# A change to a kernel

A Trainium2 kernel in raw Bass. Each change is traced through the code before it is run; then its result is given, and at the end why.

## The inputs

From the reference program:

~~~python
D_MODEL = 2048
BATCH = 1
SEQ = 256
DEPTH = 2
CHUNK = 64
Q_BLOCK = 128
N_MIXERS = 2
MLA_HEADS = 16
Q_LORA = 512
KV_LORA = 512
NOPE_DIM = 128
ROPE_DIM = 64
V_DIM = 128
ROPE_THETA = 10000.0
SB_HEADS = 16
SB_HEAD_DIM = D_MODEL // SB_HEADS
N_MEM = 256
MEM_HEADS = 4
MEM_HEAD_DIM = 128
D_FF = 5632
CONV_W = 3
EPS = 1e-6
N_A = (DEPTH + 1) // 2
N_B = DEPTH // 2
kernel_name = "hybrid_mla_stickbreaking_convffn_trunk"
_drawn_inputs = setup_inputs
def setup_inputs(seed: int = 0) -> dict:
    key = jax.random.key(seed)
    ks = jax.random.split(key, 24)
    f32 = jnp.float32
    def w(k, shape, fan_in):
        return jax.random.normal(k, shape, f32) * (fan_in ** -0.5)
    def gain(k, shape):
        return 1.0 + 0.01 * jax.random.normal(k, shape, f32)
    D = D_MODEL
    return {
        "x": jax.random.normal(ks[0], (BATCH, SEQ, D), f32),
        "mem": jax.random.normal(ks[1], (BATCH, N_MEM, D), f32),
        "positions": jnp.broadcast_to(jnp.arange(SEQ, dtype=jnp.int32), (BATCH, SEQ)),
        "norm_mix": gain(ks[2], (DEPTH, D)),
        "norm_mem_q": gain(ks[3], (DEPTH, D)),
        "norm_mem_kv": gain(ks[4], (DEPTH, D)),
        "norm_ffn": gain(ks[5], (DEPTH, D)),
        "norm_final": gain(ks[6], (D,)),
        "mla_w_down": w(ks[7], (N_A, D, Q_LORA + KV_LORA + ROPE_DIM), D),
        "mla_q_norm": gain(ks[8], (N_A, Q_LORA)),
        "mla_w_uq": w(ks[9], (N_A, Q_LORA, MLA_HEADS * (NOPE_DIM + ROPE_DIM)), Q_LORA),
        "mla_kv_norm": gain(ks[10], (N_A, KV_LORA)),
        "mla_w_ukv": w(ks[11], (N_A, KV_LORA, MLA_HEADS * (NOPE_DIM + V_DIM)), KV_LORA),
        "mla_w_o": w(ks[12], (N_A, MLA_HEADS * V_DIM, D), MLA_HEADS * V_DIM),
        "sb_w_qkv": w(ks[13], (N_B, D, 3 * SB_HEADS * SB_HEAD_DIM), D),
        "sb_w_o": w(ks[14], (N_B, SB_HEADS * SB_HEAD_DIM, D), SB_HEADS * SB_HEAD_DIM),
        "mem_w_q": w(ks[15], (DEPTH, D, MEM_HEADS * MEM_HEAD_DIM), D),
        "mem_w_kv": w(ks[16], (DEPTH, D, 2 * MEM_HEADS * MEM_HEAD_DIM), D),
        "mem_w_o": w(ks[17], (DEPTH, MEM_HEADS * MEM_HEAD_DIM, D), MEM_HEADS * MEM_HEAD_DIM),
        "ffn_w_in": w(ks[18], (DEPTH, D, 2 * D_FF), D),
        "ffn_conv_w": w(ks[19], (DEPTH, CONV_W, 2 * D_FF), CONV_W),
        "ffn_conv_b": 0.02 * jax.random.normal(ks[20], (DEPTH, 2 * D_FF), f32),
        "ffn_w_out": w(ks[21], (DEPTH, D_FF, D), D_FF),
    }
def setup_inputs(seed=0):
    import zlib
    import numpy as np
    out = dict(_drawn_inputs(seed))
    spreads = {}
    factors = {'norm_mix': 8.0,
     'norm_mem_q': 8.0,
     'norm_mem_kv': 8.0,
     'norm_ffn': 5.396,
     'norm_final': 5.573,
     'mla_q_norm': 8.0,
     'mla_kv_norm': 8.0,
     'ffn_conv_b': 2.817}
    for name, (base, spread) in spreads.items():
        noise = np.random.default_rng([zlib.crc32(name.encode()), seed]).standard_normal(out[name].shape)
        drawn = base * np.exp(spread * noise) if base else spread * noise
        out[name] = __import__('jax').numpy.asarray(drawn.astype(out[name].dtype))
    for name, factor in factors.items():
        out[name] = (out[name] * factor).astype(out[name].dtype)
    return out
~~~

## The kernel

This version passes the check below. Parts that the changes do not touch are left out, as marked.

~~~python
import math
from contextlib import ExitStack
import numpy as np
import concourse.bass as bass
from concourse import mybir
D_MODEL, TOK, DEPTH = 2048, 256, 2
HEADS, HEAD_DIM, ROPE = 16, 128, 64
LORA = 512
MEM_HEADS = 4
D_FF = 5632
EPS = 1e-6
THETA = 10000.0
CHUNK = 64
P = 128
KT = D_MODEL // P
LT = LORA // P
FT = D_FF // P
GROUPS = FT // 4
TWO = 2
UNIT = 1024
RING = 4
AHEAD = RING - 1
PAIRS = HEADS // 2
BIG = -1.0e30
NORMS = ["mix0", "memq0", "memkv0", "ffn0", "mix1", "memq1", "memkv1", "ffn1", "final"]
GAIN = {n: i * KT for i, n in enumerate(NORMS)}
GAIN["cq"] = len(NORMS) * KT
GAIN["ckv"] = GAIN["cq"] + LT
CONV = GAIN["ckv"] + LT
# ... lines 30 to 37 stand in the diff
        plan[name] = tuple(at)
        length[name] = units
        for _ in range(units):
            at[1] += chunks
            chunk_end.append(at[1])
        at[0] += units
        at[2] += 0 if in_one_part(name) else tiles
    for layer in range(DEPTH):
# ... lines 46 to 54 left out
        else:
            for p in range(PAIRS):
                phase(f"sq{p}", 4, 2, 2)
                phase(f"sk{p}", 4, 2, 2)
                phase(f"sv{p}", 4, 2, 0)
        phase(f"memk{layer}", 8, 4, 4)
        for g in range(4):
            phase(f"wo{layer}_{g}", 8, 4, 4)
# ... lines 63 to 66 left out
        for g in range(GROUPS):
            phase(f"gate{layer}_{g}", 8, 4, 4)
            phase(f"up{layer}_{g}", 8, 4, 4)
        for g in range(4):
            phase(f"out{layer}_{g}", FT // 2, 4, 4)
    plan["end"] = tuple(at)
    return plan, length, chunk_end
PLAN, PLAN_UNITS, CHUNK_END = stream_plan()
# ... lines 75 to 77 left out
    return next(c for c, (lo, hi) in enumerate(X_LOTS) if lo <= n < hi)
EARLY = {0: [("A", 0), ("A", 1)], 1: [("B", 0), ("A", 2)], 2: [("B", 1), ("A", 3)], 3: [("B", 2), ("B", 3)]}
EARLIER = {0: [("A", 0), ("A", 1), ("B", 0)], 1: [("A", 2), ("A", 3), ("B", 1)], 2: [("B", 2), ("B", 3)]}
SHORT = {0: [("A", 0), ("A", 1), ("B", 0), ("B", 1)], 1: [("A", 2), ("A", 3), ("B", 2), ("B", 3)]}
FFN_STEPS = {0: [("take", 0)], 1: [("taps", 0), ("take", 1)], 2: [("finish", 0), ("taps", 1)],
             3: [("finish", 1), ("take", 2)], 4: [("taps", 2), ("take", 3)], 5: [("finish", 2), ("taps", 3)],
             6: [("finish", 3)]}
COLUMN_NORMS = ("ckv", "memkv0", "mix1", "memkv1")
class At:
    def __init__(self, it=None, units=0, chunks=0, tiles=0, heads=0, products=0):
        self.it, self.units, self.chunks, self.tiles, self.heads, self.products = it, units, chunks, tiles, heads, products
    def _add(self, base, step):
        return base if self.it is None or step == 0 else self.it * step + base
    def unit(self, n): return self._add(n, self.units)
# ... lines 92 to 98 left out
HERE = At()
def build(nc, stream, x_in, mem_in, pos_in, cols_in, mats_in, masks_in, out):
# ... lines 101 to 103 left out
    with ctx:
        def sb(name, shape, dt=f32):
            return ctx.enter_context(nc.sbuf_tensor(name, shape, dt))
        def sem(name):
            return ctx.enter_context(nc.semaphore(name))
# ... lines 109 to 111 left out
        x = sb("x", [P, KT, TOK])
        h = sb("h", [P, KT, 2 * TOK], f32r)
        act_at = nc.sbuf_base
        act = sb("act", [P, FT, 2 * TOK], f32r)
        HEAD_END = HEADS + 2 * LT
        attn = nc.alloc_sbuf_tensor_at("attn", [P, (FT - HEAD_END) * 2 * TOK], f32, offset=act_at + HEAD_END * 2 * TOK * 4)
        used = [0]
        def part(n):
            used[0] += n
            assert used[0] <= (FT - HEAD_END) * 2 * TOK
# ... lines 122 to 146 left out
        low = sb("low", [P, 2, TOK])
# ... lines 148 to 156 left out
        rstd_x = sb("rstd_x", [P, TOK + 2])
        rstd_m = sb("rstd_m", [P, TOK + 2])
        acc = sb("acc", [P, TOK])
        sq = sb("sq", [P, TOK])
# ... lines 161 to 169 left out
        chunks_done = sem("chunks_done")
        low_copied = sem("low_copied")
        tile_summed = sem("tile_summed")
# ... lines 173 to 208 left out
        conv_ready = sem("conv_ready")
        conv_step = sem("conv_step")
        conv_done = sem("conv_done")
        gate_ready = sem("gate_ready")
        prod_ready = sem("prod_ready")
        prod_hi, prod_lo = sem("prod_hi"), sem("prod_lo")
        pads_zero = sem("pads_zero")
        final_gained = sem("final_gained")
        last_squared = sem("last_squared")
        y_ready, y_pool = sem("y_ready"), sem("y_pool")
        y_stored, y_pool_stored = sem("y_stored"), sem("y_pool_stored")
        block = ctx.enter_context(nc.Block())
        NORM = {n: i for i, n in enumerate(
            ["mix0", "cq", "ckv", "memkv0", "memq0", "ffn0", "mix1", "memkv1", "memq1", "ffn1", "final"])}
        OP0, n_op = {}, 0
        for name in ("mix0", "cq", "ckv", "memkv0", "memq0", "memv0", "ffn0", "mix1", "memkv1", "memq1", "memv1", "ffn1"):
            OP0[name] = n_op
            n_op += LT if name in ("cq", "ckv") else KT // 2 if name.startswith("memv") else KT
        X0 = {"memq0": 0, "ffn0": KT, "mix1": 2 * KT, "memq1": 3 * KT, "ffn1": 4 * KT, "final": 5 * KT}
# ... lines 228 to 232 left out
        FFN_TILES = 2 * FT
        def norm_width(norm):
            return TOK + 2 if norm in COLUMN_NORMS else TOK
        def half(g):
            return 0 if g % 2 else 4
        EARLY_MEMORY = {(0, 2): (0,), (0, 3): (1, 2), (1, 0): (3,), (1, 1): (4,), (1, 2): (5,), (1, 3): (6, 7)}
        def kept_memory(layer, k):
            first = k < KT // 2
# ... lines 241 to 245 left out
        def chunk_of(phase, unit, j):
            v = PLAN[phase][0] + unit
            before = CHUNK_END[v - 1] if v else 0
            return before + j + 1
        def last_squares(n):
            return (low, tot)[(n - KT + 4) // 2][:, n % 2, :]
# ... lines 252 to 258 left out
        def _(sp):
# ... lines 260 to 271 left out
            for n in range(POOL_TILES, KT, 2):
                sp.wait_ge(y_ready, n - POOL_TILES + 2)
                sp.dma_start(out[n:n + 2, :, :].rearrange("t p n -> p t n"), y_tiles(n)).then_inc(y_stored, 16)
            sp.wait_ge(y_stored, 16 * (KT - POOL_TILES) // 2)
            sp.wait_ge(y_pool_stored, 16 * POOL_TILES // 2)
        @block.gpsimd
        def _(pool):
# ... lines 279 to 283 left out
            def sum_squares(norm, n, count, tile):
# ... lines 285 to 289 left out
                step(nc.gpsimd.tensor_tensor(sq[:, :], tile, tile, ALU.mult))
                if n < count - 1:
                    step(nc.gpsimd.tensor_tensor(acc[:, :], acc[:, :], sq[:, :], ALU.add))
                else:
                    nc.gpsimd.tensor_tensor(acc[:, :], acc[:, :], sq[:, :], ALU.add).then_inc(squares_summed, 1)
            def load_mem(c):
                pool.dma_start(mem_ring[:, c % 2, :, :], mem_in[4 * c:4 * c + 4, :, :].rearrange("t p n -> p t n")).then_inc(mem_landed[c % 2], 16)
            def x_norm(norm, count=KT):
# ... lines 298 to 300 left out
            def mem_norm(layer):
                norm = f"memkv{layer}"
                for c in range(4):
                    pool.wait_ge(mem_landed[c % 2], 16 * mem_loads(layer, 4 * c, False))
                    for t in range(4):
                        sum_squares(norm, 4 * c + t, KT, mem_ring[:, c % 2, t, :])
# ... lines 307 to 309 left out
            for n in range(KT):
                pool.wait_ge(x_landed[x_lot(n)], 16)
                sum_squares("mix0", n, KT, x[:, n, :])
# ... lines 313 to 324 left out
            pool.wait_ge(prod_lo, FT)
# ... lines 326 to 331 left out
            x_norm("final", KT - 4)
            pool.wait_ge(rstd_ready, NORM["final"] + 1)
            for n in range(POOL_TILES):
                pool.wait_ge(final_gained, n + 1)
                nc.gpsimd.tensor_tensor(y_tile(n), tmp[:, n * TOK:(n + 1) * TOK], rstd_x[:, 0:TOK], ALU.mult).then_inc(y_pool, 1)
        @block.scalar
        def _(a):
            def split(v, at=HERE):
                if v >= N_UNITS:
                    return
                s = v % RING
                a.wait_ge(w_in[s], at.ring(16 * (v // RING + 1)))
                if v >= RING:
                    a.wait_ge(chunks_done, at.chunk(CHUNK_END[v - RING]))
                nc.scalar.activation(w_hi[:, s, :], w_raw[:, s, :], ACT.Copy).then_inc(hi_split, 1)
            def take_low(t, bank, chunk, at=HERE):
                a.wait_ge(chunks_done, at.chunk(chunk))
                if t >= 2:
                    a.wait_ge(tile_summed, at.tile(t - 1))
                nc.scalar.activation(low[:, t % 2, :], banks[bank][:, TOK:2 * TOK], ACT.Copy).then_inc(low_copied, 1)
# ... lines 352 to 359 left out
            def x_hi(norm, n):
                a.wait_ge(x_ready, X0[norm] + n + 1)
                if norm != "final":
                    operand_hi(h[:, n, 0:TOK], x[:, n, :], GAIN[norm] + n)
                elif n < POOL_TILES:
                    nc.scalar.activation(tmp[:, n * TOK:(n + 1) * TOK], x[:, n, :], ACT.Identity,
                                         scale=cols[:, GAIN[norm] + n:GAIN[norm] + n + 1], bias=0.0).then_inc(final_gained, 1)
                elif n >= KT - 4:
                    nc.scalar.activation(last_squares(n), x[:, n, :], ACT.Square).then_inc(last_squared, 1)
            def residual_side(phase, norm, g, bank0, places):
                _, _, t0 = PLAN[phase]
# ... lines 371 to 377 stand in the diff
                        else:
                            x_hi(norm, 4 * g + j)
                return side
            def exps(s, segs, scale, bank, at=HERE, to=probs, behind=0):
# ... lines 382 to 398 left out
            a.dma_start(cols[:, 0:KT], cols_in[:, 0:KT]).then_inc(gain_landed, 16)
            a.preload_act_table_set("natural_log_exp_and_others")
            a.wait_ge(gain_landed, 16)
            for v in range(AHEAD):
# ... lines 403 to 405 left out
                split(v)
            v0 = PLAN["cq"][0]
            for l in range(8):
                split(v0 + l + AHEAD)
                if l == 2:
                    a.dma_start(rope_a.bitcast(i32), pos_in).then_inc(pos_landed, 16)
                    a.dma_start(mats[:, :, :], mats_in).then_inc(consts_landed, 16)
                    a.dma_start(cols[:, KT:N_COLS], cols_in[:, KT:N_COLS]).then_inc(consts_landed, 16)
                    a.dma_start(masks[:, :], masks_in).then_inc(consts_landed, 16)
                for n in (2 * l + 6, 2 * l + 7):
                    if n < KT:
# ... lines 417 to 419 left out
            v0, _, t0 = PLAN["ckv"]
            for l in range(8):
                split(v0 + l + AHEAD)
                if l == 0:
                    root("mix0", rstd_x[:, :])
# ... lines 425 to 434 left out
            for l in range(2):
                split(v0 + l + AHEAD)
# ... lines 437 to 442 left out
            def mla_stage(p, at, attend):
# ... lines 444 to 447 left out
                def early_memory(i):
                    if at is HERE:
                        for k in EARLY_MEMORY.get((p, i), ()):
                            mem_hi(0, k)
                split(v0 + AHEAD, at)
                early_memory(0)
                split(v0 + 1 + AHEAD, at)
# ... lines 455 to 459 left out
                split(v0 + 2 + AHEAD, at)
# ... lines 461 to 464 left out
                split(v0 + 3 + AHEAD, at)
# ... lines 466 to 535 left out
            def projections(layer):
                norm = f"memq{layer}"
                for g in range(4):
                    phase = f"wo{layer}_{g}"
                    v0 = PLAN[phase][0]
                    side = residual_side(f"wo{layer}_{g - 1}", norm, g - 1, half(g - 1), EARLY) if g else None
                    for l in range(8):
                        split(v0 + l + AHEAD)
                        if g == 0 and l == 0:
                            root(f"memkv{layer}", rstd_m[:, :])
                        if g == 0 and l < 4:
                            take_low(PLAN[f"memk{layer}"][2] + l, l, chunk_of(f"memk{layer}", 7, l))
                        if side:
                            side(l)
                v0 = PLAN[f"memq{layer}"][0]
                again = [k for k in range(KT) if kept_memory(layer, k)[2]]
                side = residual_side(f"wo{layer}_3", norm, 3, half(3), EARLY)
                for l in range(8):
                    split(v0 + l + AHEAD)
                    side(l)
# ... lines 556 to 559 left out
                for l in range(8):
                    split(PLAN[f"memv{layer}"][0] + l + AHEAD)
                    if l == 0:
                        root(norm, rstd_x[:, :])
# ... lines 564 to 569 left out
                split(PLAN[f"memo{layer}_0"][0] + AHEAD)
                for i in range(MEM_HEADS):
                    head_hi(o0 + i, act[:, i, 0:TOK], half(4) + 3 - i % 2)
                split(PLAN[f"memo{layer}_0"][0] + 1 + AHEAD)
                for g in range(1, 4):
                    side = residual_side(f"memo{layer}_{g - 1}", f"ffn{layer}", g - 1, half(g), SHORT)
                    for l in range(2):
                        split(PLAN[f"memo{layer}_{g}"][0] + l + AHEAD)
                        side(l)
            def ffn(layer):
                last_norm = "mix1" if layer == 0 else "final"
                c0 = CONV + layer * 4 * FFN_TILES
                n0 = layer * FFN_TILES
                p0 = layer * FT
# ... lines 584 to 588 left out
                def tile_side(is_up, g, at, it):
                    phase = f"{'up' if is_up else 'gate'}{layer}_{g}"
                    t0 = PLAN[phase][2]
                    first = n0 + 8 * g + 4 * is_up
                    def linear(j):
                        n = first + j
                        a.wait_ge(u_ready, at.tile(n + 1))
                        nc.scalar.activation(conv[:, j % 2, :], u_ext[:, j % 2, 2:TOK + 2], ACT.Identity,
                                             scale=conv_col(2, 4 * g + j + is_up * FT, it),
                                             bias=conv_col(3, 4 * g + j + is_up * FT, it)).then_inc(conv_ready, 1)
# ... lines 599 to 608 left out
                    def take(j):
                        take_low(t0 + j, half(1 + is_up) + j, chunk_of(phase, 7, j), at)
                    steps = {"take": take, "taps": linear, "finish": finish}
                    def side(l):
                        for kind, j in FFN_STEPS.get(l, ()):
                            steps[kind](j)
                    return side
                def stage(phase, n_units, side, at=HERE):
                    for l in range(n_units):
                        split(PLAN[phase][0] + l + AHEAD, at)
                        side(l)
                stage(f"gate{layer}_0", 8, residual_side(f"memo{layer}_3", f"ffn{layer}", 3, half(4), EARLY))
                root(f"ffn{layer}", rstd_x[:, :])
                a.preload_act_table_set("silu_and_others")
                with a.Fori(0, (GROUPS - 1) // TWO) as it:
                    at = At(it, units=TWO * 16, chunks=TWO * 64, tiles=TWO * 8, products=TWO * 4)
                    for g in range(TWO):
                        stage(f"up{layer}_{g}", 8, tile_side(0, g, at, it), at)
                        stage(f"gate{layer}_{g + 1}", 8, tile_side(1, g, at, it), at)
                stage(f"up{layer}_{GROUPS - 1}", 8, tile_side(0, GROUPS - 1, HERE, None))
# ... lines 629 to 635 stand in the diff
            mla_stage(1, HERE, True)
            with a.Fori(0, PAIRS // 2 - 1) as it:
                at = At(it, units=8, chunks=14, tiles=10, heads=4)
                mla_stage(2, at, True)
# ... lines 640 to 643 left out
            stick_stage(0, HERE, residual_side("out0_3", "mix1", 3, half(4), EARLIER), False)
# ... lines 645 to 652 left out
            side = residual_side("out1_3", "final", 3, half(4), EARLY)
            for l in range(4):
                side(l)
            root("final", rstd_x[:, :])
# ... lines 657 to 660 left out
        def _(dve):
            def split(v, at=HERE):
                if v >= N_UNITS:
                    return
                s = v % RING
                dve.wait_ge(hi_split, at.unit(v + 1))
                nc.vector.tensor_tensor(w_lo[:, s, :], w_raw[:, s, :], w_hi[:, s, :], ALU.subtract).then_inc(lo_split, 1)
            def take_sum(t, bank, at=HERE):
                dve.wait_ge(low_copied, at.tile(t + 1))
# ... lines 670 to 675 stand in the diff
            def times_rstd(dst, src, rstd, scale=None):
                if scale is None:
                    return nc.vector.tensor_tensor(dst, src, rstd[:, 0:TOK], ALU.mult)
                return nc.vector.scalar_tensor_tensor(dst, src, scale, rstd[:, 0:TOK], ALU.mult, ALU.mult)
# ... lines 680 to 682 left out
            def x_lo(norm, n):
                if norm != "final":
                    operand_lo(h[:, n, TOK:2 * TOK], x[:, n, :], GAIN[norm] + n, h[:, n, 0:TOK], OP0[norm] + n)
            def find_rstd(norm, dst, bank, ratio=1.0):
                i, w = NORM[norm], norm_width(norm)
                v, t, dst = norm_v[:, 0:w], norm_t[:, 0:w], dst[:, 0:w]
                dve.wait_ge(stat_done, i + 1)
                nc.vector.tensor_scalar(v, banks[bank][:, 0:w], ratio, EPS, ALU.mult, ALU.add).then_inc(mean_ready, 1)
                dve.wait_ge(root_ready, i + 1)
                nc.vector.scalar_tensor_tensor(t, dst, -0.5, dst, ALU.mult, ALU.mult).then_inc(newton, 1)
                dve.wait_ge(newton, 2 * i + 1)
                nc.vector.tensor_tensor(t, t, v, ALU.mult).then_inc(newton, 1)
                dve.wait_ge(newton, 2 * i + 2)
                nc.vector.scalar_tensor_tensor(dst, t, 1.5, dst, ALU.add, ALU.mult).then_inc(rstd_ready, 1)
                dve.wait_ge(rstd_ready, i + 1)
            def residual_side(phase, norm, g, bank0, places):
                t0 = PLAN[phase][2]
                def side(l, kinds="AB"):
                    for kind, j in places.get(l, ()):
                        n = 4 * g + j
# ... lines 703 to 709 stand in the diff
                            nc.vector.tensor_tensor(x[:, n, :], x[:, n, :], total_tile, ALU.add).then_inc(x_ready, 1)
                        elif norm != "final":
                            x_lo(norm, 4 * g + j)
                return side
            def store_v(dst, bank0, width, rstd, phase, unit, at=HERE, col=0):
                dve.wait_ge(chunks_done, at.chunk(chunk_of(phase, unit, 1)))
                for t in range(2):
                    ins = nc.vector.tensor_scalar(dst(t), banks[bank0 + t][:, col:col + width], rstd[:, TOK + t:TOK + t + 1], None, ALU.mult)
# ... lines 718 to 745 left out
            def rope_angle():
# ... lines 747 to 754 left out
                link(nc.vector.tensor_scalar(rope_a, rope_b, 1.0 / turn, shift, ALU.mult, ALU.add))
                link(nc.vector.tensor_scalar(rope_a, rope_a, shift, None, ALU.subtract))
                link(nc.vector.scalar_tensor_tensor(rope_b, rope_a, -part1, rope_b, ALU.mult, ALU.add))
                link(nc.vector.scalar_tensor_tensor(rope_b, rope_a, -part2, rope_b, ALU.mult, ALU.add))
                link(nc.vector.scalar_tensor_tensor(rope_b, rope_a, -part3, rope_b, ALU.mult, ALU.add))
                nc.vector.tensor_scalar(rope_a, rope_b, math.pi * (1 - 1e-7), -math.pi * (1 - 1e-7), ALU.min, ALU.max).then_inc(angle_ready, 1)
            def rope_cos():
                dve.wait_ge(trig_ready, 1)
                link(nc.vector.tensor_tensor(cos, cos, cos, ALU.mult))
                link(nc.vector.tensor_scalar(cos, cos, -2.0, 1.0, ALU.mult, ALU.add))
            def rotate(n, dsts, bank, at=HERE):
# ... lines 766 to 769 left out
                for rows, dst in dsts:
                    ins = nc.vector.tensor_tensor(dst, rope_b[rows, :], q_rot[rows, :], ALU.add)
# ... lines 772 to 776 left out
            for v in range(AHEAD):
                for n in (2 * v, 2 * v + 1):
                    first_lo(n)
                split(v)
            for l in range(8):
                split(PLAN["cq"][0] + l + AHEAD)
                for n in (2 * l + 6, 2 * l + 7):
                    if n < KT:
                        first_lo(n)
            dve.wait_ge(consts_landed, 48)
            for l in range(8):
                split(PLAN["ckv"][0] + l + AHEAD)
                if l == 0:
                    find_rstd("mix0", rstd_x[:, :], 7)
                if l < 4:
                    times_rstd(latent[:, l, :], whole("cq", 7, l, l), rstd_x).then_inc(latent_ready, 1)
# ... lines 793 to 799 left out
            for l in range(2):
                split(PLAN["krope"][0] + l + AHEAD)
                for n in (2 * l, 2 * l + 1):
                    times_rstd(latent[:, LT + n, :], whole("ckv", 7, n, 4 + n), rstd_x).then_inc(latent_ready, 1)
# ... lines 804 to 810 left out
            def mla_stage(p, at, attend):
# ... lines 812 to 819 left out
                if p == 0:
                    times_rstd(rope_a, whole("krope", 1, 0, 2), rstd_x).then_inc(rope_in, 1)
                split(v0 + AHEAD, at)
                early_memory(0)
                if attend:
                    row_tops(s, SEGS, SOFT, 4, at)
                    times_rstd(rope_a, whole(f"r{p}", 0, 0, 7, at), rstd_q).then_inc(rope_in, 1)
                split(v0 + 1 + AHEAD, at)
                early_memory(1)
                if p == 0:
# ... lines 830 to 832 left out
                    times_rstd(rope_a, whole("r0", 0, 0, 4), rstd_q).then_inc(rope_in, 1)
# ... lines 834 to 837 left out
                times_rstd(q_sb[:, e, 0, :], whole(f"q{p}", 0, 0, qb, at), rstd_q).then_inc(scaled, 1)
                if attend:
                    row_tops(s + 1, SEGS, SOFT, 4, at)
                times_rstd(q_sb[:, e, 1, :], whole(f"q{p}", 0, 1, qb + 1, at), rstd_q).then_inc(scaled, 1)
# ... lines 842 to 849 left out
                for j in range(2):
                    times_rstd(k_sb[:, e, j, :], whole(f"k{p}", 0, j, kb + j, at), rstd_kv).then_inc(scaled, 1)
# ... lines 852 to 861 left out
            def stick_softplus(b, at):
                dve.wait_ge(stick_act, at.product(4 * b + 3))
                nc.vector.scalar_tensor_tensor(sb_sp, banks[STICK_Z][:, 0:384], 0.0, sb_w, ALU.max, ALU.add).then_inc(stick_sp, 1)
                dve.wait_ge(sp_hi_ready, at.head(b + 1))
                nc.vector.tensor_tensor(sp_lo, sb_sp, sp_hi, ALU.subtract).then_inc(sp_split, 1)
            def stick_stage(p, at, side, attend):
# ... lines 868 to 871 left out
                for l in range(12):
# ... lines 873 to 876 left out
                    if l in (4, 5):
                        j = l - 4
                        times_rstd(q_sb[:, e, j, :], take_sum(PLAN[f"sq{p}"][2] + j, qb + j, at), rstd_x, 1.0 / math.sqrt(HEAD_DIM)).then_inc(scaled, 1)
                    if l in (8, 9):
                        j = l - 8
                        times_rstd(k_sb[:, e, j, :], take_sum(PLAN[f"sk{p}"][2] + j, kb + j, at), rstd_x).then_inc(scaled, 1)
# ... lines 883 to 913 left out
            def projections(layer):
                norm = f"memq{layer}"
                for g in range(4):
                    side = residual_side(f"wo{layer}_{g - 1}", norm, g - 1, half(g - 1), EARLY) if g else None
                    for l in range(8):
# ... lines 919 to 921 left out
                        if g == 0 and l < 4:
                            times_rstd(mem_k[:, l, :], take_sum(PLAN[f"memk{layer}"][2] + l, l), rstd_m).then_inc(scaled, 1)
                        if side:
                            side(l)
                side = residual_side(f"wo{layer}_3", norm, 3, half(3), EARLY)
                again = [k for k in range(KT) if kept_memory(layer, k)[2]]
                for l in range(8):
                    split(PLAN[f"memq{layer}"][0] + l + AHEAD)
                    side(l)
# ... lines 931 to 934 left out
                for l in range(8):
# ... lines 936 to 938 left out
                    split(PLAN[f"memv{layer}"][0] + l + AHEAD)
                    if l == 0:
                        find_rstd(norm, rstd_x[:, :], half(3) + 3)
                    if l < 2:
                        for j in (2 * l, 2 * l + 1):
                            times_rstd(q_sb[:, j // 2, j % 2, :], whole(f"memq{layer}", 7, j, half(4) + j), rstd_x).then_inc(scaled, 1)
# ... lines 945 to 949 left out
                for i in range(MEM_HEADS):
                    head_lo(o0 + i, act[:, i, TOK:2 * TOK], act[:, i, 0:TOK], half(4) + 3 - i % 2)
                    if i == 1:
                        split(PLAN[f"memo{layer}_0"][0] + AHEAD)
                split(PLAN[f"memo{layer}_0"][0] + 1 + AHEAD)
                for g in range(1, 4):
                    side = residual_side(f"memo{layer}_{g - 1}", f"ffn{layer}", g - 1, half(g), SHORT)
                    for l in range(2):
                        side(l, "A")
                        split(PLAN[f"memo{layer}_{g}"][0] + l + AHEAD)
                        side(l, "B")
            def ffn(layer):
                last_norm = "mix1" if layer == 0 else "final"
                c0 = CONV + layer * 4 * FFN_TILES
                n0, p0 = layer * FFN_TILES, layer * FT
# ... lines 965 to 969 left out
                def tile_side(is_up, g, at, it):
                    t0 = PLAN[f"{'up' if is_up else 'gate'}{layer}_{g}"][2]
                    first = n0 + 8 * g + 4 * is_up
                    def taps(j):
                        n, c = first + j, 4 * g + j + is_up * FT
                        dve.wait_ge(conv_ready, at.tile(n + 1))
                        nc.vector.scalar_tensor_tensor(conv[:, j % 2, :], u_ext[:, j % 2, 1:TOK + 1], conv_col(1, c, it),
                                                       conv[:, j % 2, :], ALU.mult, ALU.add).then_inc(conv_step, 1)
                        dve.wait_ge(conv_step, at.tile(n + 1))
                        nc.vector.scalar_tensor_tensor(conv[:, j % 2, :], u_ext[:, j % 2, 0:TOK], conv_col(0, c, it),
                                                       conv[:, j % 2, :], ALU.mult, ALU.add).then_inc(conv_done, 1)
# ... lines 981 to 993 left out
                    def take(j):
                        times_rstd(u_ext[:, j % 2, 2:TOK + 2], take_sum(t0 + j, half(1 + is_up) + j, at), rstd_x).then_inc(u_ready, 1)
                    steps = {"take": take, "taps": taps, "finish": finish}
                    def side(l):
                        for kind, j in FFN_STEPS.get(l, ()):
                            steps[kind](j)
                    return side
                def stage(phase, n_units, side, at=HERE):
                    for l in range(n_units):
                        split(PLAN[phase][0] + l + AHEAD, at)
                        side(l)
                stage(f"gate{layer}_0", 8, residual_side(f"memo{layer}_3", f"ffn{layer}", 3, half(4), EARLY))
                find_rstd(f"ffn{layer}", rstd_x[:, :], half(4) + 3)
                nc.vector.memset(u_ext[:, :, 0:2], 0.0).then_inc(pads_zero, 1)
                dve.wait_ge(pads_zero, layer + 1)
                with dve.Fori(0, (GROUPS - 1) // TWO) as it:
                    at = At(it, units=TWO * 16, chunks=TWO * 64, tiles=TWO * 8, products=TWO * 4)
                    for g in range(TWO):
                        stage(f"up{layer}_{g}", 8, tile_side(0, g, at, it), at)
                        stage(f"gate{layer}_{g + 1}", 8, tile_side(1, g, at, it), at)
# ... lines 1014 to 1020 stand in the diff
            mla_stage(1, HERE, True)
            with dve.Fori(0, PAIRS // 2 - 1) as it:
                at = At(it, units=8, chunks=14, tiles=10, heads=4)
                mla_stage(2, at, True)
# ... lines 1025 to 1028 left out
            stick_stage(0, HERE, residual_side("out0_3", "mix1", 3, half(4), EARLIER), False)
# ... lines 1030 to 1032 left out
                stick_stage(2, at, no_side, True)
                stick_stage(3, at, no_side, True)
            memory(1, stick_tail(), {})
            projections(1)
            ffn(1)
            side = residual_side("out1_3", "final", 3, half(4), EARLY)
            for l in range(4):
                side(l)
            find_rstd("final", rstd_x[:, :], half(3) + 3)
            for n in range(POOL_TILES, KT):
                nc.vector.scalar_tensor_tensor(y_tile(n), x[:, n, :], cols[:, GAIN["final"] + n:GAIN["final"] + n + 1],
                                               rstd_x[:, 0:TOK], ALU.mult, ALU.mult).then_inc(y_ready, 1)
        @block.tensor
        def _(pe):
            mm = nc.tensor.matmul
            def unit(v, ks, width, bank_of, operand, first, last, free=None, at=HERE, parts=2):
                s = v % RING
                pe.wait_ge(lo_split, at.unit(v + 1))
                for j in range(width // P):
                    if first and free:
                        free(j)
                    bank = banks[bank_of(j)]
                    for i, k in enumerate(ks):
                        c = i * width + j * P
                        a = operand(k)
                        if parts == 2:
                            mm(bank[:, :], w_hi[:, s, c:c + P], a, start=first and i == 0, stop=False)
                        else:
                            mm(bank[:, 0:TOK], w_hi[:, s, c:c + P], a[:, 0:TOK], start=first and i == 0, stop=False)
                            mm(bank[:, 0:TOK], w_hi[:, s, c:c + P], a[:, TOK:2 * TOK], start=False, stop=False)
                    for i, k in enumerate(ks):
                        c = i * width + j * P
                        a = operand(k)
                        ins = mm(bank[:, 0:TOK], w_lo[:, s, c:c + P], a[:, 0:TOK], start=False, stop=last and i == len(ks) - 1)
                    ins.then_inc(chunks_done, 1)
            def token_unit(v, ks, width, bank0, operand, first, last, free=None, at=HERE):
                s = v % RING
                pe.wait_ge(lo_split, at.unit(v + 1))
                if first and free:
                    free()
                for t in range(2):
                    bank = banks[bank0 + t][:, 0:width]
                    for i, k in enumerate(ks):
                        a = operand(k)
# ... lines 1077 to 1083 left out
            def from_act(k): return act[:, k, :]
            def from_cq(k): return act[:, HEADS + k, :]
            def from_ckv(k): return act[:, HEADS + LT + k, :]
            def stat(norm, bank, more=()):
                pe.wait_ge(squares_summed, NORM[norm] + 1)
                b = banks[bank]
                ins = mm(b[:, 0:TOK], ONES_MEAN, acc[:, :], start=True, stop=not more)
                for i, tile in enumerate(more):
                    pe.wait_ge(last_squared, i + 1)
                    ins = mm(b[:, 0:TOK], ONES_MEAN, tile, start=False, stop=i == len(more) - 1)
                if norm in COLUMN_NORMS:
                    for t in range(2):
                        ins = mm(b[:, TOK + t:TOK + t + 1], acc[:, t * P:(t + 1) * P], ONES_MEAN[:, 0:1], start=False, stop=True, skip_group_check=True)
                ins.then_inc(stat_done, 1)
            def summed(t, at=HERE):
                pe.wait_ge(tile_summed, at.tile(t + 1))
            def group(phase, ks_total, bank0, operand, free, ready=None, after=None, at=HERE, parts=2):
                v0 = PLAN[phase][0]
                n = ks_total // 2
# ... lines 1103 to 1109 stand in the diff
                return lambda k: pe.wait_ge(op_lo, OP0[norm] + k + 1)
            def mla_scores(s, e, i, at):
                b = banks[4]
                if s:
# ... lines 1114 to 1127 left out
            def weigh_values(o, bank, v_of, first, second, cols2, ready, at=HERE, behind=0):
                ready()
# ... lines 1130 to 1141 left out
            def mla_stage(p, at, attend):
# ... lines 1143 to 1154 left out
                unit(v0, latents, P, lambda j: 7 if p else 4, from_cq, True, True, free_r, at, 1)
# ... lines 1156 to 1159 left out
                def free_q(j):
                    if p:
                        pe.wait_ge(scaled, at.scaled(4 * p + j - 1))
                    elif j == 1:
                        pe.wait_ge(mean_ready, NORM["cq"] + 1)
                unit(v0 + 1, latents, 2 * P, lambda j: qb + j, from_cq, True, True, free_q, at, 1)
                if p == 0:
                    rot(0, 5)
                    stat("ckv", 6)
# ... lines 1169 to 1173 left out
                def free_k(j):
                    if p:
                        pe.wait_ge(v_stored, at.pair(p))
                    elif j == 0:
# ... lines 1178 to 1180 left out
                unit(v0 + 2, latents, 2 * P, lambda j: kb + j, from_ckv, True, True, free_k, at, 1)
# ... lines 1182 to 1229 left out
            def stick_stage(p, at, attend):
# ... lines 1231 to 1245 left out
                for l in range(12):
# ... lines 1247 to 1256 left out
                    if p == 0 and l == 3:
                        pe.wait_ge(x_ready, X0["mix1"] + KT)
# ... lines 1259 to 1276 left out
            def memory(layer, tail, free_low, v_count):
                v0 = PLAN[f"memk{layer}"][0]
                def free(j):
# ... lines 1280 to 1290 left out
                stat(f"memkv{layer}", half(0) + 3)
            def memo_taken(layer, g):
                return lambda j: pe.wait_ge(x_ready, X0[f"ffn{layer}"] + 4 * g + j + 1)
            def projections(layer):
                mem_t = PLAN[f"memk{layer}"][2]
                o_first = O0[f"mix{layer}"]
                for g in range(4):
                    t0 = PLAN[f"wo{layer}_{g}"][2]
                    def free(j, g=g, t0=t0):
# ... lines 1300 to 1304 left out
                        elif g == 1:
                            summed(mem_t + j)
                        else:
                            summed(t0 + j - 8)
                    def heads_ready(k):
                        pe.wait_ge(o_lo, o_first + k + 1)
                    group(f"wo{layer}_{g}", HEADS, half(g), from_act, free, heads_ready if g == 0 else None)
                t2, t3 = PLAN[f"wo{layer}_2"][2], PLAN[f"wo{layer}_3"][2]
                def query_stat(l):
                    if l == 7:
                        summed(t3 + 3)
                        stat(f"memq{layer}", half(3) + 3)
                group(f"memq{layer}", KT, half(4), from_h, lambda j: summed(t2 + j), norm_ready(f"memq{layer}"), query_stat, parts=1)
# ... lines 1318 to 1339 left out
                for l in range(8):
# ... lines 1341 to 1343 left out
                    token_unit(v0 + l, (2 * l, 2 * l + 1), 4 * P, half(3), lambda k: kept_memory(layer, k)[1], l == 0, l == 7,
                               lambda: summed(t3 + 1))
                    for piece, i in beside.get(l, ()):
# ... lines 1347 to 1349 left out
                def free_first(j):
                    if j == 0:
                        pe.wait_ge(v_stored, values_stored + 2)
                    elif j == 3:
# ... lines 1354 to 1356 left out
                unit(v0, (0, 1), 4 * P, lambda j: half(5) + j, from_act, True, False, free_first, parts=1)
                pe.wait_ge(o_lo, o0 + MEM_HEADS)
                unit(v0 + 1, (2, 3), 4 * P, lambda j: half(5) + j, from_act, False, True, parts=1)
                for g in range(1, 4):
                    group(f"memo{layer}_{g}", MEM_HEADS, half(g + 1), from_act,
                          memo_taken(layer, g - 2) if g > 1 else None, parts=1)
            def ffn(layer):
                def free_of(phase):
                    t0 = PLAN[phase][2]
                    return lambda j, at=HERE: summed(t0 + j - 8, at)
                def ffn_stat(l):
                    if l == 6:
                        memo_taken(layer, 3)(3)
                        stat(f"ffn{layer}", half(4) + 3)
                group(f"gate{layer}_0", KT, half(1), from_h, memo_taken(layer, 2), norm_ready(f"ffn{layer}"), ffn_stat)
                pe.wait_ge(mean_ready, NORM[f"ffn{layer}"] + 1)
                with pe.Fori(0, (GROUPS - 1) // TWO) as it:
                    at = At(it, units=TWO * 16, chunks=TWO * 64, tiles=TWO * 8, products=TWO * 4)
                    for g in range(TWO):
                        free_up, free_gate = free_of(f"up{layer}_{g}"), free_of(f"gate{layer}_{g + 1}")
                        group(f"up{layer}_{g}", KT, half(2), from_h, lambda j: free_up(j, at), at=at)
                        group(f"gate{layer}_{g + 1}", KT, half(1), from_h, lambda j: free_gate(j, at), at=at)
                group(f"up{layer}_{GROUPS - 1}", KT, half(2), from_h, free_of(f"up{layer}_{GROUPS - 1}"))
                for g in range(4):
                    ready = (lambda k: pe.wait_ge(prod_lo, layer * FT + k + 1)) if g == 0 else None
                    group(f"out{layer}_{g}", FT, half(g + 1), from_act, free_of(f"out{layer}_{g}"), ready,
                          parts=1 if in_one_part(f"out{layer}_{g}") else 2)
            group("cq", KT, 0, from_h, None, norm_ready("mix0"), parts=1)
            pe.wait_ge(consts_landed, 48)
            stat("mix0", 7)
            def free_ckv(j):
                if j == 3:
                    pe.wait_ge(mean_ready, 1)
            group("ckv", KT, 4, from_h, free_ckv, parts=1)
            v0 = PLAN["krope"][0]
            stat("cq", 1)
            for l in range(2):
                unit(v0 + l, tuple(range(8 * l, 8 * l + 8)), P, lambda j: 2, from_h, l == 0, l == 1,
                     lambda j: pe.wait_ge(latent_ready, 3), parts=1)
# ... lines 1396 to 1406 left out
            with pe.Fori(0, PAIRS // 2 - 1) as it:
                at = At(it, units=24, chunks=48, tiles=8, heads=4, products=16)
                stick_stage(2, at, True)
                stick_stage(3, at, True)
            memory(1, stick_tail(), lambda j: summed(PLAN[f"sk{PAIRS - 1}"][2] + j), V0["mix1"] + PAIRS)
            projections(1)
            ffn(1)
            summed(PLAN["out1_2"][2] + 3)
            stat("final", half(3) + 3, [last_squares(n) for n in range(KT - 4, KT)])
def units_of(w, ks, n0, width):
    tiles = w.shape[0] // P
    w = w.reshape(tiles // ks, ks, P, w.shape[1])[:, :, :, n0:n0 + width]
    return w.transpose(0, 2, 1, 3).reshape(tiles // ks, P, ks * width)
def weight_stream(w):
    units = []
    for layer in range(DEPTH):
# ... lines 1423 to 1456 left out
    for layer in range(DEPTH):
        rows += [w["norm_mix"][layer], w["norm_mem_q"][layer], w["norm_mem_kv"][layer], w["norm_ffn"][layer]]
    rows += [w["norm_final"], w["mla_q_norm"][0], w["mla_kv_norm"][0]]
    for layer in range(DEPTH):
# ... lines 1461 to 1467 left out
        half = i % ROPE < ROPE // 2
# ... lines 1469 to 1480 left out
def kernel(**inputs):
# ... lines 1482 to 1485 left out
    arrays = {
        "stream": weight_stream(w),
        "x_in": np.ascontiguousarray(w["x"][0].T.reshape(KT, P, TOK)),
        "mem_in": np.ascontiguousarray(w["mem"][0].T.reshape(KT, P, TOK)),
# ... lines 1490 to 1495 left out
    args = [nc.dram_tensor(n, a.shape, mybir.dt.from_np(a.dtype), kind="ExternalInput").ap() for n, a in arrays.items()]
    out = nc.dram_tensor("out", (KT, P, TOK), mybir.dt.float32, kind="ExternalOutput").ap()
# ... lines 1498 to 1501 left out
~~~

## The check

Each version is built for the chip and then run in the instruction-level simulator with its race detector on. The run must end, and the outputs must be finite and agree with the reference within bounds. A version can fail by a data race, a semaphore race, a deadlock, NaN or inf, wrong values, a read of memory that it has not written, or a refusal by the build. The simulator fills memory that was never written with NaN and refuses most reads of bytes that still belong to an earlier tile.

## Change 1, to the kernel above

~~~diff
--- before.py
+++ after.py
@@ -30,8 +30,10 @@
 INV_FREQ = CONV + DEPTH * 4 * 2 * FT
 N_COLS = INV_FREQ + 1
 def in_one_part(phase):
-    return phase[:4] not in ("memk", "gate") and phase[:2] not in ("wo", "up", "sq", "sk") and \
-        (phase[:3] != "out" or phase[-2:] == "_3")
+    return phase[:4] not in ("memk", "gate") and phase[:2] not in ("wo", "up", "sq", "sk") and phase[:3] != "out"
+LAST_WHOLE = 3
+def low_early(phase):
+    return phase[:3] == "out" and phase[-2:] == "_3"
 def stream_plan():
     plan, length, at, chunk_end = {}, {}, [0, 0, 0], []
     def phase(name, units, chunks, tiles):
@@ -371,7 +373,7 @@
                 last = PLAN_UNITS[phase] - 1
                 def side(l):
                     for kind, j in places.get(l, ()):
-                        if kind == "A" and in_one_part(phase):
+                        if kind == "A" and (in_one_part(phase) or low_early(phase)):
                             continue
                         if kind == "A":
                             take_low(t0 + j, bank0 + j, chunk_of(phase, last, j))
@@ -629,7 +631,15 @@
                 a.preload_act_table_set("natural_log_exp_and_others")
                 stage(f"out{layer}_0", FT // 2, tile_side(1, GROUPS - 1, HERE, None))
                 for g in range(1, 4):
-                    stage(f"out{layer}_{g}", FT // 2, residual_side(f"out{layer}_{g - 1}", last_norm, g - 1, half(g), EARLY))
+                    phase, side = f"out{layer}_{g}", residual_side(f"out{layer}_{g - 1}", last_norm, g - 1, half(g), EARLY)
+                    n, (v0, _, t0) = FT // 2, PLAN[phase]
+                    for l in range(n):
+                        split(v0 + l + AHEAD)
+                        side(l)
+                        i = l - (n - LAST_WHOLE)
+                        if low_early(phase) and i >= 0:
+                            for j in ((0, 1), (2,), (3,))[i]:
+                                take_low(t0 + j, half(g + 1) + j, chunk_of(phase, n - LAST_WHOLE - 1, j))
             def no_side(l):
                 pass
             mla_stage(0, HERE, False)
@@ -670,6 +680,9 @@
                 nc.vector.tensor_tensor(tot[:, t % 2, :], low[:, t % 2, :], banks[bank][:, 0:TOK], ALU.add).then_inc(tile_summed, 1)
                 dve.wait_ge(tile_summed, at.tile(t + 1))
                 return tot[:, t % 2, :]
+            def add_low(t, n):
+                dve.wait_ge(low_copied, t + 1)
+                nc.vector.tensor_tensor(x[:, n, :], x[:, n, :], low[:, t % 2, :], ALU.add).then_inc(tile_summed, 1)
             def whole(phase, unit, j, bank, at=HERE):
                 dve.wait_ge(chunks_done, at.chunk(chunk_of(phase, unit, j)))
                 return banks[bank][:, 0:TOK]
@@ -703,7 +716,9 @@
                         if kind not in kinds:
                             continue
                         if kind == "A":
-                            if in_one_part(phase):
+                            if low_early(phase):
+                                dve.wait_ge(tile_summed, t0 + j + 1)
+                            if in_one_part(phase) or low_early(phase):
                                 total_tile = whole(phase, PLAN_UNITS[phase] - 1, j, bank0 + j)
                             else:
                                 total_tile = take_sum(t0 + j, bank0 + j)
@@ -1014,7 +1029,15 @@
                 stage(f"up{layer}_{GROUPS - 1}", 8, tile_side(0, GROUPS - 1, HERE, None))
                 stage(f"out{layer}_0", FT // 2, tile_side(1, GROUPS - 1, HERE, None))
                 for g in range(1, 4):
-                    stage(f"out{layer}_{g}", FT // 2, residual_side(f"out{layer}_{g - 1}", last_norm, g - 1, half(g), EARLY))
+                    phase, side = f"out{layer}_{g}", residual_side(f"out{layer}_{g - 1}", last_norm, g - 1, half(g), EARLY)
+                    n, (v0, _, t0) = FT // 2, PLAN[phase]
+                    for l in range(n):
+                        split(v0 + l + AHEAD)
+                        side(l)
+                        i = l - (n - LAST_WHOLE)
+                        if low_early(phase) and i >= 0:
+                            for j in ((0, 1), (2,), (3,))[i]:
+                                add_low(t0 + j, 4 * g + j)
             def no_side(l):
                 pass
             mla_stage(0, HERE, False)
@@ -1103,7 +1126,8 @@
                 for l in range(n):
                     if ready:
                         ready(2 * l + 1)
-                    unit(v0 + l, (2 * l, 2 * l + 1), 4 * P, lambda j: bank0 + j, operand, l == 0, l == n - 1, free, at, parts)
+                    whole = parts == 1 or low_early(phase) and l >= n - LAST_WHOLE
+                    unit(v0 + l, (2 * l, 2 * l + 1), 4 * P, lambda j: bank0 + j, operand, l == 0, l == n - 1, free, at, 1 if whole else 2)
                     if after:
                         after(l)
             def norm_ready(norm):
~~~

### Trace

1. The hunks in order.
   - `in_one_part` now excludes every `out` phase. `LAST_WHOLE = 3` and `low_early` (true for `out0_3` and `out1_3`) are new. `stream_plan` therefore gives each `out{layer}_3` four tiles.
   - ACT `residual_side` skips kind "A" for `low_early`.
   - ACT `ffn` opens the stage loop and calls `take_low` in the last three units of `out_3`. It touches `low`, banks half(4)+j = 4..7, `chunks_done`, `tile_summed` and `low_copied`.
   - DVE gains `add_low`, which touches `x`, `low`, `low_copied` and `tile_summed`.
   - DVE `residual_side` waits on `tile_summed`, then reads the bank through `whole`.
   - DVE `ffn` calls `add_low` in the last three units.
   - PE `group` uses parts 1 for units l >= 19 of 22.

2. Numbering. Is every tile counted once on each semaphore? `out_3` takes t0..t0+3. ACT gives four `low_copied` increments: l=19 gives j=0,1, l=20 gives j=2, and l=21 gives j=3. DVE gives four `tile_summed` increments in the same order. Later phases take their tiles from `PLAN`, so they shift by four. The loop steps (`tiles=TWO * 8`, stick `tiles=8`) contain no `out` phase. `free_of("out_3")` waits for t0+j-8, the tile of `out_1` in the same banks. The stick stage's first frees are left out. The printed counts agree.

3. Arithmetic. Units 0..18 run `mm(bank[:, :], w_hi, a)`, so columns 256:512 hold w_hi times the low operand. Units 19..21 put both w_hi products and the w_lo product in `bank[:, 0:TOK]`. `chunk_of(phase, n - LAST_WHOLE - 1, j)` names unit 18, the last one that writes columns 256:512. The low part is added to `x` by `add_low` and the rest by the "A" step. The sum is complete, with nothing added twice.

4. Do `low` slots collide?
   - At l=19, `take_low(t0)` and `take_low(t0+1)` wait for `tile_summed` >= t0-1 and t0. Those are tiles of `out_2`, summed in l=0..2.
   - At l=20, t0+2 waits for t0+1, given by DVE's first `add_low` of l=19. At l=21, t0+3 waits for t0+2.
   - In the final norm, ACT writes `last_squares(12)` into `low` only after `x_ready` for tile 12. That increment sits on a DVE instruction behind all four `add_low` reads. The Trainium skill states that the VectorE queue is strict FIFO, and the increment is attached to an engine instruction. This closes on that order.

5. Is `x` safe? `add_low` writes x[:, 12..15, :]. The ffn norm's readers finished before `rstd` of that norm, since the statistic waits for `squares_summed` and x_lo follows ACT's h. The second add to the same tile is on DVE too, and the Trainium skill warns that the drain does not make a same-engine read-after-write safe. The line `dve.wait_ge(tile_summed, t0 + j + 1)` stands before it and covers that `add_low`. Closed.

6. Is there a cycle of waits? At l=19 ACT issues split(v0+22), which waits for CHUNK_END of unit v0+18, then both copies. DVE's split(v0+22) waits for that `hi_split`, then `add_low` waits for `low_copied`. ACT's `tile_summed` wait at l=20 needs only the DVE work of l=19. In layer 1, `split` returns for v >= N_UNITS, and `take_low` still waits for its chunk. PE waits only for `lo_split`. There is no cycle.

7. What does PE do in banks 4..7 while ACT reads them? ACT's copy is `activation(low[:, t % 2, :], banks[bank][:, TOK:2 * TOK], ACT.Copy)`, released by chunk j of unit 18.
   - PE's unit 19 needs `pe.wait_ge(lo_split, at.unit(v + 1))`, and its weights were split at l=16, long before. `free` is called only when `first`, so units 19..21 wait for no `low_copied` or `tile_summed`.
   - For j=0, ACT reads bank 4, columns 256:512, after unit 18 chunk 0. PE may write bank 4, columns 0:256, in unit 19 chunk 0, then again in units 20 and 21.
   - For j=3, ACT reads bank 7 at l=21 after waiting for tile t0+1. Nothing keeps PE from being in any of units 19..21 of bank 7.

8. Does the split of columns close this? The bytes are disjoint, so the value copied is not altered by an ordinary overwrite. The bank and all four partition quadrants are the same, however. The Trainium skill's PSUM page says that a TensorE write and a ScalarE access to one bank and quadrant at once raise `PSUM_COLLISION`, even in disjoint columns, and that colliding readers mostly get wrong data. It asks for a guard by bank and quadrant. It permits a partial-sum read in mid-group only when synchronised.
   - The old version read each of these banks only after its own chunk of unit `PLAN_UNITS[phase] - 1`, when PE was done with that bank for the phase.
   - Here PE has up to three more units in the bank, and no wait orders them with the copy. The suspicion stands.

9. Could timing or an indirect wait keep them apart? The refill wait at l=19 of layer 0 chains ACT behind unit 18, and no refill wait chains PE's units 19 to 21 behind the copy. `lo_split` for units 20 and 21 comes from DVE splits at l=17 and 18, before DVE's first `add_low` of l=19. So PE's three last units are independent of all four copies. The overlap is unordered in both layers.

10. Are the other reads safe? The final `whole` waits for unit 21 chunk j, after which PE leaves the bank. `stat("final", half(3) + 3, ...)` is in bank 3, guarded by `summed(PLAN["out1_2"][2] + 3)`. New operands are legal: ACT reads PSUM, and DVE adds two fp32 SBUF tiles. The copy also comes before any `stop=True` in that bank. The Trainium skill describes `last_mm` as having no effect on hardware.

11. Weighing. Counts, slot reuse, sums and waits all close. The one open item is the unordered pair in step 7: ACT's copy from banks 4..7 against PE's writes of units 19..21, first met in `out0_3`. If the detector works by bank it is reported there as a PSUM conflict. If it works by bytes, the pair is disjoint and the values are right. The bank rule is explicit and nothing printed orders the pair, so the forecast leans to a bank conflict, with real room for a pass.

Verdict before the run: it fails with a data race (chance of passing: 46 in 100).

### Result

The version failed with a data race.

~~~text
PsumBankConflict: PSUM bank conflict (core 0): Activation READ(bank4) and the earlier PE WRITE(bank4) both use PSUM bank 4, partitions 0-31, and nothing orders them: the earlier instruction is PE instruction #6633 and engine Activation is only synchronized with PE instructions through #6627.
Prior Instruction I-13359 :  PE Matmult out=[dt.float32@bank4_set:[[512, 128], [1, 256]]] in=[dt.float32r@act_set+19968:[[22528, 128], [1, 256]], dt.float32r@w_lo_set+3584:[[4096, 128], [1, 128]]] start_tensor_calc=False stop_tensor_calc=False tile_size=(128, 128) tile_position=(0, 0)  update:S[chunks_done]++1
Current Instruction I-2645 : ACT Activation wait:S[tile_summed]>=119 out=[dt.float32@low_set:[[512, 128], [1, 256]]] in=[dt.float32@bank4_set+256:[[512, 128], [1, 256]], 0, 1, 0] func=ActivationFunctionType.Copy  update:S[low_copied]++1
~~~

## Trying a fix

Steps 7 to 9 found it: Activation's bank4 copy (wait 119) against PE #6633, unit 19's first chunk; 6627 ends unit 18. PE must wait for `low_copied` per bank. Copies 2 and 3 must move to l=19, since ACT's l=20 split awaits unit 19.

~~~diff
--- before.py
+++ after.py
@@ -638,6 +638,6 @@
                         side(l)
                         i = l - (n - LAST_WHOLE)
-                        if low_early(phase) and i >= 0:
-                            for j in ((0, 1), (2,), (3,))[i]:
+                        if low_early(phase) and i == 0:
+                            for j in range(4):
                                 take_low(t0 + j, half(g + 1) + j, chunk_of(phase, n - LAST_WHOLE - 1, j))
             def no_side(l):
@@ -1036,6 +1036,6 @@
                         side(l)
                         i = l - (n - LAST_WHOLE)
-                        if low_early(phase) and i >= 0:
-                            for j in ((0, 1), (2,), (3,))[i]:
+                        if low_early(phase) and i == 0:
+                            for j in range(4):
                                 add_low(t0 + j, 4 * g + j)
             def no_side(l):
@@ -1069,5 +1069,5 @@
         def _(pe):
             mm = nc.tensor.matmul
-            def unit(v, ks, width, bank_of, operand, first, last, free=None, at=HERE, parts=2):
+            def unit(v, ks, width, bank_of, operand, first, last, free=None, at=HERE, parts=2, hold=None):
                 s = v % RING
                 pe.wait_ge(lo_split, at.unit(v + 1))
@@ -1075,4 +1075,6 @@
                     if first and free:
                         free(j)
+                    if hold:
+                        hold(j)
                     bank = banks[bank_of(j)]
                     for i, k in enumerate(ks):
@@ -1128,5 +1130,6 @@
                         ready(2 * l + 1)
                     whole = parts == 1 or low_early(phase) and l >= n - LAST_WHOLE
-                    unit(v0 + l, (2 * l, 2 * l + 1), 4 * P, lambda j: bank0 + j, operand, l == 0, l == n - 1, free, at, 1 if whole else 2)
+                    hold = (lambda j: pe.wait_ge(low_copied, PLAN[phase][2] + j + 1)) if low_early(phase) and l == n - LAST_WHOLE else None
+                    unit(v0 + l, (2 * l, 2 * l + 1), 4 * P, lambda j: bank0 + j, operand, l == 0, l == n - 1, free, at, 1 if whole else 2, hold)
                     if after:
                         after(l)
~~~

Each bank's copy now follows its unit 18 chunk and precedes PE's unit 19 write there, in both layers. Copies 2 and 3 wait only for `add_low` of l=19, which needs ACT's earlier split and copies, so no cycle closes. Counts keep their order. What remains is a left-out line that counts tiles across `out0_3`, or a refusal of the read before `stop=True`; neither is likely. Chance of passing: 80 in 100.

The patched version stopped with an error in the simulator.

~~~text
RuntimeError: Attempt to read from psum tensor bank4 but that data is in the middle of an accumulation group. 
~~~

### A second try, on top of the first

The first try's waits removed the bank conflict; a second fault that it hid now shows. The message says that bank4 is read in the middle of an accumulation group. `group` opens it at l == 0 and gives `stop` only at l == n - 1, unit 21, while ACT's `take_low` reads the bank after unit 18. Ending the group at unit 18 alone would leave units 19 to 21 continuing a closed one. A repair needs two whole groups per bank: units 0..18, summed into `x` by `take_sum`, and units 19..21 with their own start. That start overwrites columns 0:256, so PE must wait for `tile_summed`, after both reads. The early add then needs its own semaphore, `low_added`, because `tile_summed` now marks `tot`, not `x`.

~~~diff
--- before.py
+++ after.py
@@ -173,4 +173,5 @@
         low_copied = sem("low_copied")
         tile_summed = sem("tile_summed")
+        low_added = sem("low_added")
         v_stored = sem("v_stored")
         op_hi, op_lo = sem("op_hi"), sem("op_lo")
@@ -681,7 +682,7 @@
                 dve.wait_ge(tile_summed, at.tile(t + 1))
                 return tot[:, t % 2, :]
-            def add_low(t, n):
-                dve.wait_ge(low_copied, t + 1)
-                nc.vector.tensor_tensor(x[:, n, :], x[:, n, :], low[:, t % 2, :], ALU.add).then_inc(tile_summed, 1)
+            def add_low(t, n, bank):
+                early = take_sum(t, bank)
+                nc.vector.tensor_tensor(x[:, n, :], x[:, n, :], early, ALU.add).then_inc(low_added, 1)
             def whole(phase, unit, j, bank, at=HERE):
                 dve.wait_ge(chunks_done, at.chunk(chunk_of(phase, unit, j)))
@@ -718,5 +719,5 @@
                         if kind == "A":
                             if low_early(phase):
-                                dve.wait_ge(tile_summed, t0 + j + 1)
+                                dve.wait_ge(low_added, 4 * int(phase[3]) + j + 1)
                             if in_one_part(phase) or low_early(phase):
                                 total_tile = whole(phase, PLAN_UNITS[phase] - 1, j, bank0 + j)
@@ -1038,5 +1039,5 @@
                         if low_early(phase) and i == 0:
                             for j in range(4):
-                                add_low(t0 + j, 4 * g + j)
+                                add_low(t0 + j, 4 * g + j, half(g + 1) + j)
             def no_side(l):
                 pass
@@ -1069,5 +1070,5 @@
         def _(pe):
             mm = nc.tensor.matmul
-            def unit(v, ks, width, bank_of, operand, first, last, free=None, at=HERE, parts=2, hold=None):
+            def unit(v, ks, width, bank_of, operand, first, last, free=None, at=HERE, parts=2):
                 s = v % RING
                 pe.wait_ge(lo_split, at.unit(v + 1))
@@ -1075,6 +1076,4 @@
                     if first and free:
                         free(j)
-                    if hold:
-                        hold(j)
                     bank = banks[bank_of(j)]
                     for i, k in enumerate(ks):
@@ -1130,6 +1129,8 @@
                         ready(2 * l + 1)
                     whole = parts == 1 or low_early(phase) and l >= n - LAST_WHOLE
-                    hold = (lambda j: pe.wait_ge(low_copied, PLAN[phase][2] + j + 1)) if low_early(phase) and l == n - LAST_WHOLE else None
-                    unit(v0 + l, (2 * l, 2 * l + 1), 4 * P, lambda j: bank0 + j, operand, l == 0, l == n - 1, free, at, 1 if whole else 2, hold)
+                    first = l == 0 or low_early(phase) and l == n - LAST_WHOLE
+                    last = l == n - 1 or low_early(phase) and l == n - LAST_WHOLE - 1
+                    unit(v0 + l, (2 * l, 2 * l + 1), 4 * P, lambda j: bank0 + j, operand, first, last,
+                         (lambda j: summed(PLAN[phase][2] + j)) if l else free, at, 1 if whole else 2)
                     if after:
                         after(l)
~~~

Both reads of a bank now follow a closed group, and PE's new start waits for the sum, the way the kernel already frees banks. `low_added` counts 1..4 in layer 0 and 5..8 in layer 1, so the final add sees the early one. Copies still wait only for sums of earlier tiles, so no cycle arises. Risks are one more semaphore, and left-out lines that count tiles across `out0_3`. Chance of passing: 83 in 100.

The patched version passed the check.

The run confirms both cures: a bank's sum follows a closed group, and PE's new start follows that sum. It ran in the simulator, not on a chip. Given up: the copies are no longer spread over l=19 to 21, and PE's unit 19 waits in each bank for that bank's sum. The first try's "Copies 2 and 3 wait only for `add_low` of l=19" and the second's "Copies still wait only for sums" omit the copies' wait on `chunks_done`; it asks for unit 18, which waits for none of these copies, so it closes no cycle.

## Why change 1 failed

Two rules decide the case. The PSUM page of the Trainium skill guards by bank and 32-partition quadrant, so columns 0:256 and 256:512 of one bank are no protection. Before the change ACT did not read these banks in `out_3`, which was in one part; DVE read each only after that bank's last chunk of the phase.

The second rule is the simulator's: it refuses a read of PSUM data that is in the middle of an accumulation group, one not yet closed by a `stop`. The old read followed the `stop` of the last unit; the early copy did not wait for it.

On a chip. A chip is harmed too (not run): the PSUM page gives `PSUM_COLLISION` for TensorE write against ScalarE read when they overlap, disjoint columns included, with mostly wrong data read.

The trace in hindsight. Steps 7 to 9 decided the first fault: disjoint columns, same bank, no wait from PE to the copy.

Step 7 is false for layer 0: "Nothing keeps PE from being in any of units 19..21 of bank 7". At l=21 `split(v0 + 24)` waits for the end of unit v0+20, so only unit 21 can meet the j=3 copy. In layer 1 `split` returns early, so there all three can. Step 8's "no wait orders them with the copy" is too wide in layer 0 for the same reason: the j=2 copy at l=20 follows unit 19, and the j=3 copy follows units 19 and 20.

Step 10 says "The copy also comes before any `stop=True` in that bank". No wait held unit 21 behind the copy, so this was not assured. Where the first try made it so, the simulator refused the read: the step saw the second fault and set it aside by what `last_mm` does on hardware. So step 11's "one open item" is false: there were two.

The result settles step 11's doubt whether the detector goes by bank or bytes: by bank. Step 2 left the stick stage's frees open, being left-out lines; the patched version, which keeps the four tiles of each `out{layer}_3`, passed with them.

To carry over. When a read of part of a PSUM bank is moved into the middle of an accumulation, check that a wait holds the later matmuls of that bank and quadrant until the read ends, whatever columns each touches, and, for the simulator, that the group is closed before the read (a chip allows a synchronised read in mid-group); otherwise split the sum into two groups, the second started after the read or sent to another bank.
